# Rotating the tensor engine's per-expert loop in the mixture-of-experts stage, with a padded size table and a new code alignment

A Trainium2 kernel in raw Bass, reviewed for correctness before it was run.

## The reference

~~~python
import jax, jax.numpy as jnp
from jax import lax
import numpy as np
D_MODEL = 1024
BATCH = 1
SEQ = 1024
DEPTH = 1
D_MIX = D_MODEL
CONV_WIDTH = D_MIX // 2
CONV_K = 3
RWKV_WIDTH = D_MIX - CONV_WIDTH
RWKV_HEAD = 64
RWKV_HEADS = RWKV_WIDTH // RWKV_HEAD
LORA_DECAY = 64
LORA_ICLR = 64
LORA_GATE = 128
RWKV_COLS = 3 * RWKV_WIDTH + LORA_DECAY + LORA_ICLR + LORA_GATE
IN_COLS = 3 * CONV_WIDTH + RWKV_COLS
N_EXPERTS = 32
TOP_K = 4
D_FF = D_MODEL
SWIGLU_LIMIT = 7.0
SWIGLU_ALPHA = 1.702
EXPERT_BLOCK = 128
RMS_EPS = 1e-5
GN_EPS = 64e-5
kernel_name = "hybrid_shortconv_rwkv7_moe_block"
def rms_norm(x, w):
    xf = x.astype(jnp.float32)
    y = xf * lax.rsqrt(jnp.mean(xf * xf, axis=-1, keepdims=True) + RMS_EPS)
    return (y * w.astype(jnp.float32)).astype(x.dtype)
def token_shift(p, mu):
    prev = jnp.pad(p, ((0, 0), (1, 0), (0, 0)))[:, :-1]
    return p + (prev - p) * mu
def causal_dwconv(u, w):
    S = u.shape[1]
    up = jnp.pad(u, ((0, 0), (CONV_K - 1, 0), (0, 0)))
    y = w[0] * up[:, 0:S]
    for j in range(1, CONV_K):
        y = y + w[j] * up[:, j:j + S]
    return y
def rwkv7_scan(r, w, k, v, a, b):
    Bsz, S, H, N = r.shape
    def step(state, inp):
        r_t, w_t, k_t, v_t, a_t, b_t = inp
        sa = jnp.einsum('bhij,bhj->bhi', state, a_t)
        state = (state * w_t[:, :, None, :]
                 + sa[..., :, None] * b_t[..., None, :]
                 + v_t[..., :, None] * k_t[..., None, :])
        y_t = jnp.einsum('bhij,bhj->bhi', state, r_t)
        return state, y_t
    xs = (jnp.moveaxis(r, 1, 0), jnp.moveaxis(w, 1, 0), jnp.moveaxis(k, 1, 0),
          jnp.moveaxis(v, 1, 0), jnp.moveaxis(a, 1, 0), jnp.moveaxis(b, 1, 0))
    s0 = jnp.zeros((Bsz, H, N, N), jnp.float32)
    _, ys = lax.scan(step, s0, xs)
    return jnp.moveaxis(ys, 0, 1)
def hybrid_mixer(xn, w_in, conv_w, mu_shift, w0, w_decay_up, a0, w_iclr_up, w_gate_up,
                 k_k, k_a, r_k, ln_x_w, ln_x_b, w_out):
    f32 = jnp.float32
    Bsz, S, _ = xn.shape
    H, N = RWKV_HEADS, RWKV_HEAD
    p = xn @ w_in
    c_b, c_c, c_h, p_rwkv = jnp.split(p, [CONV_WIDTH, 2 * CONV_WIDTH, 3 * CONV_WIDTH], axis=-1)
    y_conv = c_b * causal_dwconv(c_c * c_h, conv_w)
    q = token_shift(p_rwkv, mu_shift)
    o1 = 3 * RWKV_WIDTH
    r, k, v, d_w, d_a, d_g = jnp.split(
        q, [RWKV_WIDTH, 2 * RWKV_WIDTH, o1, o1 + LORA_DECAY, o1 + LORA_DECAY + LORA_ICLR], axis=-1)
    w_log = -jax.nn.softplus(-(w0 + jnp.tanh(d_w) @ w_decay_up).astype(f32)) - 0.5
    decay = jnp.exp(-jnp.exp(w_log))
    iclr = jax.nn.sigmoid((a0 + d_a @ w_iclr_up).astype(f32))
    g = jax.nn.sigmoid(d_g) @ w_gate_up
    def heads(t):
        return t.astype(f32).reshape(Bsz, S, H, N)
    r, k, v, decay, iclr = heads(r), heads(k), heads(v), heads(decay), heads(iclr)
    kk = k * k_k.astype(f32).reshape(H, N)
    kk = kk / jnp.maximum(jnp.linalg.norm(kk, axis=-1, keepdims=True), 1e-12)
    k = k * (1.0 + (iclr - 1.0) * k_a.astype(f32).reshape(H, N))
    y = rwkv7_scan(r, decay, k, v, -kk, kk * iclr)
    mean = jnp.mean(y, axis=-1, keepdims=True)
    var = jnp.mean(jnp.square(y - mean), axis=-1, keepdims=True)
    y = ((y - mean) * lax.rsqrt(var + GN_EPS) * ln_x_w.astype(f32).reshape(H, N)
         + ln_x_b.astype(f32).reshape(H, N))
    y = y + jnp.sum(r * k * r_k.astype(f32), axis=-1, keepdims=True) * v
    y_rwkv = y.reshape(Bsz, S, RWKV_WIDTH).astype(xn.dtype) * g
    return jnp.concatenate([y_conv, y_rwkv], axis=-1) @ w_out
def moe_ffn(xn, router_w, router_b, gu_w, gu_b, dn_w, dn_b):
    f32 = jnp.float32
    Bsz, S, D = xn.shape
    T = Bsz * S
    xt = xn.reshape(T, D)
    logits = xt.astype(f32) @ router_w.astype(f32) + router_b.astype(f32)
    top_vals, top_idx = lax.top_k(logits, TOP_K)
    gates = jax.nn.softmax(top_vals, axis=-1)
    n_pairs = T * TOP_K
    flat_e = top_idx.reshape(-1).astype(jnp.int32)
    flat_tok = jnp.arange(n_pairs, dtype=jnp.int32) // TOP_K
    flat_g = gates.reshape(-1)
    order = jnp.argsort(flat_e)
    se = flat_e[order]
    counts = jnp.bincount(flat_e, length=N_EXPERTS)
    starts = jnp.cumsum(counts) - counts
    pcounts = (counts + EXPERT_BLOCK - 1) // EXPERT_BLOCK * EXPERT_BLOCK
    pends = jnp.cumsum(pcounts)
    pstarts = pends - pcounts
    dest = pstarts[se] + (jnp.arange(n_pairs, dtype=jnp.int32) - starts[se])
    n_rows = -(-n_pairs // EXPERT_BLOCK) * EXPERT_BLOCK + N_EXPERTS * EXPERT_BLOCK
    n_blocks = n_rows // EXPERT_BLOCK
    row_tok = jnp.zeros((n_rows,), jnp.int32).at[dest].set(flat_tok[order])
    row_gate = jnp.zeros((n_rows,), f32).at[dest].set(flat_g[order])
    blk_e = jnp.minimum(
        jnp.searchsorted(pends, jnp.arange(n_blocks, dtype=jnp.int32) * EXPERT_BLOCK, side='right'),
        N_EXPERTS - 1).astype(jnp.int32)
    xs = xt[row_tok].reshape(n_blocks, EXPERT_BLOCK, D)
    def expert_block(args):
        xb, e = args
        h = xb @ gu_w[e] + gu_b[e]
        x_glu = jnp.minimum(h[:, 0::2], SWIGLU_LIMIT)
        x_lin = jnp.clip(h[:, 1::2], -SWIGLU_LIMIT, SWIGLU_LIMIT)
        act = x_glu * jax.nn.sigmoid(SWIGLU_ALPHA * x_glu) * (x_lin + 1.0)
        return act @ dn_w[e] + dn_b[e]
    yb = lax.map(expert_block, (xs, blk_e)).reshape(n_rows, D)
    contrib = (yb.astype(f32) * row_gate[:, None]).astype(xt.dtype)
    y = jnp.zeros((T, D), xt.dtype).at[row_tok].add(contrib)
    return y.reshape(Bsz, S, D)
def setup_inputs(seed: int = 0) -> dict:
    key = jax.random.key(seed)
    ks = jax.random.split(key, 26)
    f32 = jnp.float32
    L, D, H, N = DEPTH, D_MODEL, RWKV_HEADS, RWKV_HEAD
    def nrm(k, shape, scale):
        return jax.random.normal(k, shape, f32) * scale
    return {
        "x": nrm(ks[0], (BATCH, SEQ, D), 1.0),
        "norm_mix_w": 1.0 + nrm(ks[1], (L, D), 0.02),
        "w_in": nrm(ks[2], (L, D, IN_COLS), D ** -0.5),
        "conv_w": nrm(ks[3], (L, CONV_K, CONV_WIDTH), CONV_K ** -0.5),
        "mu_shift": jax.random.uniform(ks[4], (L, RWKV_COLS), f32, 0.0, 1.0),
        "w0": jax.random.uniform(ks[5], (L, RWKV_WIDTH), f32, -6.0, 1.0),
        "w_decay_up": nrm(ks[6], (L, LORA_DECAY, RWKV_WIDTH), 0.1),
        "a0": nrm(ks[7], (L, RWKV_WIDTH), 0.3),
        "w_iclr_up": nrm(ks[8], (L, LORA_ICLR, RWKV_WIDTH), 0.1),
        "w_gate_up": nrm(ks[9], (L, LORA_GATE, RWKV_WIDTH), LORA_GATE ** -0.5),
        "k_k": 0.85 + nrm(ks[10], (L, RWKV_WIDTH), 0.05),
        "k_a": 1.0 + nrm(ks[11], (L, RWKV_WIDTH), 0.05),
        "r_k": nrm(ks[12], (L, H, N), 0.1),
        "ln_x_w": 1.0 + nrm(ks[13], (L, RWKV_WIDTH), 0.02),
        "ln_x_b": nrm(ks[14], (L, RWKV_WIDTH), 0.02),
        "w_out": nrm(ks[15], (L, D_MIX, D), D_MIX ** -0.5),
        "norm_ffn_w": 1.0 + nrm(ks[16], (L, D), 0.02),
        "router_w": nrm(ks[17], (L, D, N_EXPERTS), D ** -0.5),
        "router_b": nrm(ks[18], (L, N_EXPERTS), 0.01),
        "gu_w": nrm(ks[19], (L, N_EXPERTS, D, 2 * D_FF), D ** -0.5),
        "gu_b": nrm(ks[20], (L, N_EXPERTS, 2 * D_FF), 0.01),
        "dn_w": nrm(ks[21], (L, N_EXPERTS, D_FF, D), D_FF ** -0.5),
        "dn_b": nrm(ks[22], (L, N_EXPERTS, D), 0.01),
        "norm_final_w": 1.0 + nrm(ks[23], (D,), 0.02),
    }
def reference(x, norm_mix_w, w_in, conv_w, mu_shift, w0, w_decay_up, a0, w_iclr_up, w_gate_up,
              k_k, k_a, r_k, ln_x_w, ln_x_b, w_out, norm_ffn_w, router_w, router_b,
              gu_w, gu_b, dn_w, dn_b, norm_final_w):
    h = x
    for l in range(DEPTH):
        h = h + hybrid_mixer(rms_norm(h, norm_mix_w[l]), w_in[l], conv_w[l], mu_shift[l], w0[l],
                             w_decay_up[l], a0[l], w_iclr_up[l], w_gate_up[l], k_k[l], k_a[l],
                             r_k[l], ln_x_w[l], ln_x_b[l], w_out[l])
        h = h + moe_ffn(rms_norm(h, norm_ffn_w[l]), router_w[l], router_b[l],
                        gu_w[l], gu_b[l], dn_w[l], dn_b[l])
    return rms_norm(h, norm_final_w)
_drawn_inputs = setup_inputs
def setup_inputs(seed=0):
    import zlib
    import numpy as np
    out = dict(_drawn_inputs(seed))
    spreads = {}
    factors = {'ln_x_b': 3.048, 'gu_b': 8.0, 'dn_b': 8.0, 'norm_final_w': 2.907}
    for name, (base, spread) in spreads.items():
        noise = np.random.default_rng([zlib.crc32(name.encode()), seed]).standard_normal(out[name].shape)
        drawn = base * np.exp(spread * noise) if base else spread * noise
        out[name] = __import__('jax').numpy.asarray(drawn.astype(out[name].dtype))
    for name, factor in factors.items():
        out[name] = (out[name] * factor).astype(out[name].dtype)
    return out
~~~

## The kernel before

This version passed the check below.

Parts that the change does not touch are left out, as marked.

~~~python
import concourse.bass as bass
from concourse import mybir
from contextlib import ExitStack
import math
import numpy as np
FP = mybir.dt.float32
I32 = mybir.dt.int32
ALU = mybir.AluOpType
ACT = mybir.ActivationFunctionType
AX = mybir.AxisListType
P = 128
T = 1024
D = 1024
KT = D // P
TT = T // P
HALF = 512
CONV = 512
RW = 512
RT = RW // P
N = 64
L = 64
NCH = T // L
LORA = 64
E = 32
TOPK = 4
F = 1024
C = 160
REST = C - P
SIZES = [P, 144, C]
PIECES = P // REST
PW = D // PIECES
ENTRY = 2 + 2 * PIECES
FETCH_BLOCK = 256
ROUNDS = -(-T // C)
LIST = ROUNDS * C
TRASH = C
RMS_EPS = 1e-5
GN_EPS = 64e-5
KAPPA = math.exp(-0.5)
LIMIT = 7.0
ALPHA = 1.702
LEVELS = [2, 4, 8, 16, 32]
MU, W0, A0, KKW, KAW, RKW, LNW, LNB, CVW = 0, 14, 18, 22, 26, 30, 34, 38, 42
NWM = 54
NPRM = NWM + KT
K_ID, K_ONES2, K_MG, K_ID2, K_M1, K_ME, K_M1T = 0, 128, 256, 384, 448, 512, 832
K_MIX = 896
K_TRI, K_ALL, K_EXP = K_MIX, K_MIX + 128, K_MIX + 256
K_POS, K_TOK, K_PIECE = K_MIX + 288, K_MIX + 288 + 2 * P, K_MIX + 288 + 2 * P + 2 * TT
NCONST = K_PIECE + 1
def constants():
# ... lines 52 to 61 left out
    def off(b, row, col):
        return (row // b % 2 == 1) & (col // b == row // b - 1)
    c[:, K_M1:K_M1 + L] = off(1, pl, t)
    for n, b in enumerate(LEVELS):
# ... lines 66 to 75 left out
    c[:, K_PIECE:K_PIECE + 1] = PIECES * 2 * T + p // REST
    return c
def entries(row):
    v = np.zeros(row.shape + (ENTRY,), np.int32)
    v[..., 0] = row
    for g in range(PIECES):
        v[..., 2 + 2 * g] = PIECES * row + g
    return v
class Chain:
    def __init__(self, eng, sem, base=0):
# ... lines 86 to 90 left out
def build(nc, x, w_in_t, prm_d, lora_d, wgate_d, normw_d, w_out, router_w, router_b, gub_d, gu_w, dn_w,
          dn_b, consts_d, list0_d, entry_d, out, conv_d, bonus_d, xn_d, acc_d, list_d):
    ctx = ExitStack()
    with ctx:
        def sem(name):
            return ctx.enter_context(nc.semaphore(name))
        def sb(name, shape, dt=FP):
            return ctx.enter_context(nc.sbuf_tensor(name, shape, dt))
        arena = sb("arena", [P, 196 * 256])
        def at(kb, *shape):
            n = math.prod(shape)
            o = int(kb * 256)
            v = arena[:, o:o + n]
            if len(shape) == 2:
                v = v.rearrange("p (a b) -> p a b", b=shape[1])
            elif len(shape) == 3:
                v = v.rearrange("p (a b c) -> p a b c", b=shape[1], c=shape[2])
            elif len(shape) == 4:
                v = v.rearrange("p (a b c d) -> p a b c d", b=shape[1], c=shape[2], d=shape[3])
            return v
        ps = ctx.enter_context(nc.psum_tensor("ps", [P, 8, HALF], FP))
        cst = sb("cst", [P, K_MIX])
        prm = sb("prm_sb", [P, NPRM])
        omka = sb("omka", [P, RT])
        stat = sb("stat", [P, 3, TT])
        cL = sb("cL", [P, RT, NCH])
        ident = cst[:, K_ID:K_ID + P]
        ones2 = cst[:, K_ONES2:K_ONES2 + P]
# ... lines 119 to 121 left out
        AR = at(0, RT, NCH, 2, L)
        BK = at(32, RT, NCH, 2, L)
        V = at(64, RT, T)
# ... lines 125 to 136 left out
        YF = at(96, RT, T)
        CB = 28
# ... lines 139 to 142 left out
        Vc, Tst, Est, NVs = ([at(128 + CB * s + o, RT, L) for s in range(2)] for o in (22, 23, 24, 25))
        MAt = [at(128 + CB * s + 26, 2, RT, L) for s in range(2)]
        St = [at(184 + s, RT, L) for s in range(2)]
        Sc = at(186, RT, L)
        mixT = at(128, 2 * RT, T)
        bonus_in = at(112, RT, T)
        gn_sq, gn_sd = ([at(64 + 8 * s + o, T) for s in range(2)] for o in (0, 4))
        wgate = at(167, RW)
        centre = sb("centre", [P, P])
        woA, woB = at(80, RT, D), at(176, RT, D)
        h_sb = at(96, TT, D)
        xres = [at(64 + 4 * s, D) for s in range(2)]
        sqj2 = at(72, D)
        xn2 = [at(76, D), at(172, D)]
        xn2T = [at(160 + 4 * s, KT, P) for s in range(2)]
        nw2 = at(168, D)
        rw = at(192, KT, E)
        lg, rk = at(193, E), at(193.125, E)
        hots = [at(193.5 + s * 0.125, E) for s in range(2)]
        prod4 = at(195, TOPK, E)
        hot4 = [at(194 + s * 0.5, TOPK, E) for s in range(2)]
        rb = at(193.875, E)
        cst2 = sb("cst2", [P, NCONST - K_MIX])
        tri, ones, iexp, ipos, itok, ipiece = (cst2[:, a - K_MIX:b - K_MIX] for a, b in (
            (K_TRI, K_ALL), (K_ALL, K_EXP), (K_EXP, K_POS), (K_POS, K_TOK), (K_TOK, K_PIECE), (K_PIECE, NCONST)))
        sel = at(56, TT, 2 * P)
        eoff = sb("eoff", [P, E])
        seen = sb("seen", [P, E])
        topv = sb("topv", [P, TT, 8])
        topi = sb("topi", [P, 8], mybir.dt.uint32)
        topf = sb("topf", [P, TOPK])
        gates = sb("gates", [P, TT, TOPK])
        small = sb("small", [P, 8])
        gneps = sb("gneps", [P, 1])
        spare = sb("spare", [P, 1])
        gsum = sb("gsum", [P, TT])
        slot_f = sb("slot_f", [P, TOPK])
        slot_i = sb("slot_i", [P, TT, TOPK], I32)
        entry = sb("entry", [P, TT, TOPK, ENTRY], I32)
        flags = sb("flags", [P, 8], I32)
        size_f = at(194, ROUNDS, E)
        left = at(193.75, E)
        size_i = sb("size_i", [P, ROUNDS, E + 1], I32)
        stat2 = sb("stat2", [P, 3, TT])
        stat3 = sb("stat3", [P, 3, TT])
        wslot = [at(o, KT, HALF) for o in (0, 16, 32, 64, 80, 96)]
        xg = at(48, D)
        xg2 = at(52, PW)
        xT = at(136, KT, C)
        actT = at(144, KT, C)
        dnb, dnb2 = at(152, D), at(156, PW)
        Yt = at(160, D)
        Y2 = at(164, PW)
        gub = at(168, E * 2 * KT)
        gub1 = at(170, E * 2 * KT)
        gt, lt, sgm = ([at(172 + 2 * k + s, C) for s in range(2)] for k in range(3))
        idx_g = sb("idx_g", [P, 2], I32)
        idx_g2 = sb("idx_g2", [P, 2], I32)
        idx_s = sb("idx_s", [P, 2], I32)
        idx_s2 = sb("idx_s2", [P, 2], I32)
        hf = at(0, TT, D)
        fin = at(32, TT, D)
        nw3 = at(186, D)
        sqj3 = at(68, D)
        GROUP = 2
        GROUPS = TT // GROUP
        s_x = [sem(f"x_then_sums_in{g}") for g in range(4)]
        s_par = sem("params_in")
        s_sq = sem("squares")
        s_ms = sem("mean_square")
        s_rt = sem("root")
        s_xn = sem("x_normalised")
        s_tr = sem("x_transposed")
        s_te = sem("xT_evacuated_act")
        s_tv = sem("xT_evacuated_dve")
        s_w = [sem(f"w_in{k}") for k in range(3)]
        s_pj = sem("projected")
        s_pc = sem("praw_copied")
        s_pu = sem("praw_used")
        s_lo = sem("lora_acts")
        s_pm = sem("prep_products")
        s_sg = sem("sigmoids")
        s_cu = sem("cumulated")
        s_ex = sem("exps")
        s_kk = sem("kk_ready")
# ... lines 228 to 282 left out
        CODE_SHIFT = 32
        SHARED = 6
        NR = 2 + 3 * RT
        def decay_products(i):
            return 8 * i - 2 if i else 0
        def iclr_products(i):
            return 8 * i + 2 if i else 2
        def norm_products(i):
            return 8 * i + 4
        def bonus_products(i):
            return 8 * i + 8 if i < RT - 1 else 8 * i + 6
        def weights_of(e, u):
            src = gu_w[bass.ds(4 * e + u, 1)] if u < 4 else dn_w[bass.ds(2 * e + u - 4, 1)]
            return src.rearrange("a p k n -> (a p) k n")
        def rounds(eng, body):
            body(0)
            eng.wait_ge(s_flag, 1)
            with eng.Fori(1, ROUNDS) as r:
                need = eng.value_load(flags[0:1, bass.ds(r, 1)], min_val=0, max_val=1)
                with eng.If(need > 0):
                    body(r)
        block = ctx.enter_context(nc.Block())
        def ring_pair(n):
            return 2 * (n % 3)
        @block.sync
        def _(sp):
# ... lines 309 to 319 left out
            for j in range(3):
                sp.wait_ge(s_pj, 2 * (NR + j - 2))
                sp.dma_start(win[:, (NR + j) % 3, :], w_in_t[NR + j]).then_inc(s_wcv[j], 16)
            with sp.Fori(1, RT) as i:
                for j in range(3):
                    sp.wait_ge(s_pcv, 6 * i + 2 * j - 4)
                    sp.dma_start(win[:, (NR + j) % 3, :],
                                 w_in_t[bass.ds(NR + 3 * i + j, 1)].rearrange("a p n -> (a p) n")
                                 ).then_inc(s_wcv[j], 16)
            sp.wait_ge(s_z, 2)
            def stage_bkv(c, s):
                sp.dma_start(BKc[s], BK[:, :, bass.ds(c, 1), :, :].rearrange("p r c k t -> p (r c) k t")
                             ).then_inc(s_st[s], 16)
                sp.dma_start(Vc[s], V[:, :, bass.ds(c * L, L)]).then_inc(s_st[s], 16)
            def stage_ar(c, s):
                sp.dma_start(ARc[s], AR[:, :, bass.ds(c, 1), :, :].rearrange("p r c k t -> p (r c) k t")
                             ).then_inc(s_st[s], 16)
            for s in range(2):
# ... lines 338 to 344 left out
            sp.dma_start(woA, w_out[0:RW, :].rearrange("(k p) n -> p k n", p=P)).then_inc(s_wo, 16)
            with sp.Fori(0, NCH // 2 - 1) as it:
                for s in range(2):
                    sp.wait_ge(s_bs, 2 * it + s + 1)
# ... lines 349 to 379 left out
            def bias_in(e):
                row = dn_b[e:e + 1, :] if isinstance(e, int) else dn_b[bass.ds(e, 1), :]
                sp.dma_start(dnb, row.to_broadcast([P, D])).then_inc(s_db, 16)
                for g in range(PIECES):
# ... lines 384 to 395 left out
            def expert_weights(lo, r):
                with sp.Fori(lo, E) as e:
                    for u in range(6):
                        n = r * E + e
                        if u < 4:
                            sp.wait_ge(s_gu, 8 * n + 2 * u - 6)
                        else:
                            sp.wait_ge(s_dn, 3 * n)
                        sp.dma_start(wslot[u], weights_of(e, u)).then_inc(s_wt[u], 16)
                    sp.wait_ge(s_ye, 3 * n + 6)
                    bias_in(e)
            rounds(sp, lambda r: expert_weights(1 if isinstance(r, int) else 0, r))
            sp.wait_ge(s_md, 1)
            for g in range(GROUPS):
# ... lines 410 to 418 left out
        def _(pool):
# ... lines 420 to 429 left out
            for k in range(2):
                pool.wait_ge(s_bo[k], 16 * RT // 2)
            with pool.Fori(0, RT) as i:
                pool.wait_ge(s_cd, 2 * i + 3)
                pool.dma_start(conv_d[bass.ds(i, 1)].rearrange("a p n -> (a p) n"), conv_st[:, 0, :]).then_inc(s_cvo, 16)
                pool.wait_ge(s_cvo, 16 * i + 16)
                pool.sem_inc(s_cvr, 1)
            pool.wait_ge(s_z, 2)
            bd1 = cst[:, K_M1T:K_M1T + L].unsqueeze(1).to_broadcast([P, RT, L])
            i2 = cst[:, K_ID2:K_ID2 + L].unsqueeze(1).to_broadcast([P, RT, L])
            with pool.Fori(0, NCH // 2) as it:
                for s in range(2):
                    pool.wait_ge(s_mt, 2 * it + s + 1)
# ... lines 443 to 462 left out
            def list_in(e, r, big, little, sem_in):
                o = e * LIST + r * C
                pool.dma_start(big[:, :], list_d[bass.ds(o, P), 0:2]).then_inc(sem_in, 16)
                pool.dma_start(little[:, :], list_d[bass.ds(o + P, REST), 2:ENTRY].rearrange("j (g c) -> g j c", c=2)
                               ).then_inc(sem_in, 16)
# ... lines 468 to 518 left out
        def _(act):
# ... lines 520 to 540 left out
            def copy_raw(n):
                for h in range(2):
                    act.wait_ge(s_pj, 2 * n + h + 1 if n >= 2 else 2 * h + n + 1)
                    if h == 0 and n >= 2:
                        act.wait_ge(s_pu, n - 1)
# ... lines 546 to 679 left out
            def expert_act(r):
                copy_xT(r * (E + 1))
                with act.Fori(0, E) as e:
                    n = r * E + e
                    for f in range(KT):
# ... lines 685 to 705 left out
        def _(dve):
            ch = Chain(dve, s_dv)
            nwm = prm[:, NWM:NWM + KT]
            def evacuate_dve(t):
                dve.wait_ge(s_tr, 2 * t + 2)
                src = ps[:, 4 + 2 * (t % 2):6 + 2 * (t % 2), :].rearrange("p b (k t) -> p (b k) t", t=P)
                k = 0 if t % 2 else 4
                nc.vector.tensor_tensor(xnT[:, k:KT, t * P:(t + 1) * P], src[:, k:KT, :],
                                        nwm[:, k:KT].unsqueeze(2).to_broadcast([P, KT - k, P]), ALU.mult
# ... lines 715 to 791 left out
            ch.link(nc.vector.memset(u_cv[:, 0:2], 0.0))
            with dve.Fori(0, RT) as i:
                cc = Chain(dve, s_cds, i * 3)
                w = [prm[:, bass.ds(CVW + i * 3 + j, 1)] for j in range(3)]
                for h in range(2):
                    dve.wait_ge(s_ccp, 2 * i + h + 2)
# ... lines 798 to 821 left out
            i2 = cst[:, K_ID2:K_ID2 + L].unsqueeze(1).to_broadcast([P, RT, L])
            with dve.Fori(0, NCH // 2) as it:
                cc = Chain(dve, s_cst, it * 2)
                for s in range(2):
                    b = 4 * s
                    dve.wait_ge(s_st[s], 48 * it + 48)
                    if s == 0:
                        dve.wait_ge(s_s[1], it + 1)
                    decay = cL[:, :, bass.ds(2 * it + s, 1)].unsqueeze(3).to_broadcast([P, RT, 1, 2 * L])
                    def scale_bk():
                        nc.vector.tensor_tensor(BKs[s].rearrange("p r k t -> p r (k t)").unsqueeze(2),
# ... lines 833 to 845 left out
                    nc.vector.tensor_tensor(Tst[s], Tst[s], i2, ALU.add).then_inc(s_t[s], 1)
                for l in range(len(LEVELS)):
                    me = cst[:, K_ME + l * L:K_ME + (l + 1) * L].unsqueeze(1).to_broadcast([P, RT, L])
                    for s in range(2):
# ... lines 850 to 853 left out
                    for s in range(2):
# ... lines 855 to 861 left out
                        if l:
                            dve.wait_ge(s_tt[s], 5 * it + l)
                        else:
                            dve.wait_ge(s_tt0[s], 2 * it + 2)
                        nc.vector.tensor_tensor(TTst[s], ps[:, b + 1, 0:RT * L].rearrange("p (r i) -> p r i", i=L),
                                                TTst[s], ALU.add).then_inc(s_tt[s], 1)
                for s in range(2):
                    b = 4 * s
                    if s == 0:
                        dve.wait_ge(s_s[1], it + 1)
                    else:
                        dve.wait_ge(s_s[0], it + 2)
                    decay = cL[:, :, bass.ds(2 * it + s, 1)].to_broadcast([P, RT, L])
                    nc.vector.tensor_tensor(Sc, St[s], decay, ALU.mult).then_inc(s_zv, 1)
                    dve.wait_ge(s_sa, 2 * it + s + 1)
                    aq = ps[:, b + 2, 0:RT * L].rearrange("p (r i) -> p r i", i=L)
                    sv = SAV[s].rearrange("p (r h) i -> p r h i", h=2)
                    nc.vector.tensor_copy(sv[lo, :, 0, :], aq[lo]).then_inc(s_sac, 1)
                    dve.wait_ge(s_zv, 2 * it + s + 2)
                    dve.wait_ge(s_sn, 2 * it + s + 1)
                    if s == 1:
                        dve.wait_ge(s_y[0], it + 2)
                    else:
                        dve.wait_ge(s_y[1], it + 1)
                    nc.vector.tensor_tensor(St[1 - s], ps[:, b + 3, 0:RT * L].rearrange("p (r i) -> p r i", i=L),
                                            Sc, ALU.add).then_inc(s_s[s], 1)
            dve.wait_ge(s_pi, 16 * (RT + 2))
            for i in range(RT):
                y = mixT[:, RT + i, :]
                dve.wait_ge(s_sd, i + 1)
                for h in range(2):
                    w = slice(h * HALF, (h + 1) * HALF)
                    last = nc.vector.scalar_tensor_tensor(out=y[:, w], in0=ps[:, 2 * (i % 2) + h, :],
                                                          scalar=prm[:, LNW + i:LNW + i + 1], in1=gn_sd[i % 2][:, w],
                                                          op0=ALU.mult, op1=ALU.mult)
                last.then_inc(s_nm, 1)
                dve.wait_ge(s_nm, i + 1)
                ch.link(nc.vector.scalar_tensor_tensor(out=y, in0=y, scalar=prm[:, LNB + i:LNB + i + 1],
                                                       in1=bonus_in[:, i, :], op0=ALU.add, op1=ALU.add))
                dve.wait_ge(s_gp, 2 * i + 2)
                nc.vector.tensor_tensor(y[:, 0:HALF], y[:, 0:HALF], ps[:, 6, :], ALU.mult)
                nc.vector.tensor_tensor(y[:, HALF:T], y[:, HALF:T], ps[:, 7, :], ALU.mult).then_inc(s_mix, 1)
            dve.wait_ge(s_wo, 16 * (RT + 4))
            nc.vector.memset(size_i[:, :, 0:1], 0)
            nc.vector.tensor_scalar(seen[:, :], iexp, float(LIST), None, ALU.mult)
            ch.link(nc.vector.tensor_scalar(eoff[:, :], iexp, float(LIST), None, ALU.mult))
            def residual(t):
                dve.wait_ge(s_xr[t % 2], 16 * (t // 2 + 1))
                dve.wait_ge(s_op, 2 * t + 2)
                b = 2 * (t % 2)
                nc.vector.tensor_tensor(h_sb[:, t, 0:HALF], ps[:, b, :], xres[t % 2][:, 0:HALF], ALU.add)
                nc.vector.tensor_tensor(h_sb[:, t, HALF:D], ps[:, b + 1, :], xres[t % 2][:, HALF:D],
                                        ALU.add).then_inc(s_h, 1)
            def list_slots(u):
                one_hot = hot4[u % 2]
                dve.wait_ge(s_g4, u + 1)
                ch.link(nc.vector.reciprocal(gsum[:, u:u + 1], gsum[:, u:u + 1]))
                ch.link(nc.vector.tensor_scalar(gates[:, u, :], gates[:, u, :], gsum[:, u:u + 1], None, ALU.mult))
                nc.vector.tensor_copy(entry[:, u, :, :].rearrange("p k (c two) -> p k c two", two=2)[:, :, :, 1].bitcast(FP),
                                      gates[:, u, :].unsqueeze(2).to_broadcast([P, TOPK, PIECES + 1]))
                dve.wait_ge(s_rank, u + 1)
                ch.link(nc.vector.tensor_tensor(rk, ps[:, 7, 0:E], seen[:, :], ALU.add))
                nc.vector.tensor_scalar(sel[:, u, :], ipos, rk[:, 0:1], hots[u % 2][:, 0:1], ALU.is_equal, ALU.mult)
                nc.vector.tensor_tensor(seen[:, :], ps[:, 7, E:2 * E], seen[:, :], ALU.add).then_inc(s_rku, 1)
                ch.link(nc.vector.tensor_tensor(prod4, one_hot, rk.unsqueeze(1).to_broadcast([P, TOPK, E]), ALU.mult))
                ch.link(nc.vector.reduce_sum(slot_f[:, :], prod4, AX.X))
                nc.vector.tensor_copy(slot_i[:, u, :], slot_f[:, :]).then_inc(s_slot, 1)
            for t in range(TT + 2):
                if t < TT:
                    residual(t)
                if t >= 2:
                    list_slots(t - 2)
                if t < TT:
                    dve.wait_ge(s_sq2, t + 1)
                    nc.vector.tensor_scalar(stat2[:, 1, t:t + 1], stat2[:, 0, t:t + 1], 1.0 / D, RMS_EPS,
                                            ALU.mult, ALU.add).then_inc(s_ms2, 1)
                    dve.wait_ge(s_rt2, t + 1)
                    ch.link(nc.vector.reciprocal(stat2[:, 2, t:t + 1], stat2[:, 1, t:t + 1]))
                    if t == 0:
                        dve.wait_ge(s_mi, 3 * 16)
                    if t >= 2:
                        dve.wait_ge(s_xw[t % 2], 16 * (t // 2))
                        dve.wait_ge(s_t2, 2 * t - 2)
                    nc.vector.scalar_tensor_tensor(out=xn2[t % 2], in0=h_sb[:, t, :], scalar=stat2[:, 2, t:t + 1],
                                                   in1=nw2, op0=ALU.mult, op1=ALU.mult).then_inc(s_xn2, 1)
                if 1 <= t <= TT:
# ... lines 948 to 965 left out
            nc.vector.tensor_scalar(flags[:, :], iexp[:, 0:8], float(C), small[:, 1:2], ALU.mult, ALU.is_lt
                                    ).then_inc(s_flag, 1)
            for r in range(ROUNDS):
                ch.link(nc.vector.tensor_scalar(left, seen[:, :], float(-r * C), None, ALU.add))
                ch.link(nc.vector.tensor_scalar(size_f[:, r, :], left, float(SIZES[0]), 1.0, ALU.is_gt, ALU.add))
                for z in SIZES[1:-1]:
                    ch.link(nc.vector.scalar_tensor_tensor(out=size_f[:, r, :], in0=left, scalar=float(z),
                                                           in1=size_f[:, r, :], op0=ALU.is_gt, op1=ALU.add))
            nc.vector.tensor_copy(size_i[:, :, 1:E + 1], size_f).then_inc(s_sz, 1)
            dve.wait_ge(s_mi, 4 * 16)
            ch.link(nc.vector.tensor_scalar(gub1, gub, 1.0, None, ALU.add))
            def expert_dve(r):
                with dve.Fori(0, E) as e:
                    n = r * E + e
                    for f in range(KT):
                        b = f % 2
                        dve.wait_ge(s_gu, 8 * n + f + 1)
                        nc.vector.tensor_scalar(gt[b], ps[:, b, 0:C], gub[:, bass.ds(e * 16 + 2 * f, 1)], LIMIT,
                                                ALU.add, ALU.min).then_inc(s_g1, 1)
                        nc.vector.tensor_scalar(lt[b], ps[:, b, C:2 * C], gub1[:, bass.ds(e * 16 + 2 * f + 1, 1)],
                                                LIMIT + 1, ALU.add, ALU.min).then_inc(s_gd, 1)
                        dve.wait_ge(s_gd, 8 * n + KT + f + 1)
# ... lines 988 to 1013 left out
        def _(pe):
            for _ in range(CODE_SHIFT):
                pe.sem_inc(s_pe_apart, 1)
            def project(slot, bank, h):
                for kt in range(KT):
                    last = nc.tensor.matmul(ps[:, bank + h, :], win[:, slot, kt * P:(kt + 1) * P],
                                            xnT[:, kt, h * HALF:(h + 1) * HALF], start=kt == 0, stop=kt == KT - 1)
                return last
            def tile(n, between=None):
                pe.wait_ge(s_w[n % 3], 16 * (n // 3 + 1))
# ... lines 1024 to 1029 left out
            def bonus(i):
                pe.wait_ge(s_rk, i + 1)
                if i + 1 < RT:
                    pe.wait_ge(s_sg, 4 * (i + 1) + 2)
                else:
                    pe.wait_ge(s_nr, 2 * RT)
                for h in range(2):
# ... lines 1037 to 1071 left out
            for i in range(RT):
                n = 2 + 3 * i
                tile(n, (lambda: norm(i - 1)) if i else None)
                pe.wait_ge(s_lo, 1)
                for h in range(2):
                    if i:
                        pe.wait_ge(s_nr, 2 * i + h - 1)
                    nc.tensor.matmul(ps[:, 6 + h, :], lora[0:LORA, i * P:(i + 1) * P],
                                     tdwa[0:LORA, h * HALF:(h + 1) * HALF], start=True, stop=True).then_inc(s_pm, 1)
                tile(n + 1, (lambda: bonus(i - 1)) if i else None)
                if i:
                    pe.wait_ge(s_bu, i)
# ... lines 1084 to 1088 left out
            def conv_tile(i, j):
                pe.wait_ge(s_wcv[j], 16 * i + 16)
                for h in range(2):
# ... lines 1092 to 1094 left out
                    elif j == 1:
                        pe.wait_ge(s_u, 2 * i + 1)
                    else:
                        pe.wait_ge(s_cd, 2 * i + 1)
                    project((NR + j) % 3, ring_pair(NR + j), h).then_inc(s_pcv, 1)
# ... lines 1100 to 1103 left out
            conv_tile(0, 2)
            with pe.Fori(1, RT) as i:
                for j in range(3):
                    conv_tile(i, j)
# ... lines 1108 to 1111 left out
            pe.wait_ge(s_bu, RT)
            with pe.Fori(0, NCH // 2) as it:
                for s in range(2):
                    b = 4 * s
# ... lines 1116 to 1135 left out
                    last.then_inc(s_m, 1)
                for l in range(len(LEVELS)):
                    for s in range(2):
                        b = 4 * s
# ... lines 1140 to 1167 left out
                    for s in range(2):
                        b = 4 * s
                        if l == 0:
                            pe.wait_ge(s_tt0[s], 2 * it + 2)
                        else:
                            pe.wait_ge(s_tt[s], 5 * it + l)
                        pe.wait_ge(s_e[s], 5 * it + l + 1)
# ... lines 1175 to 1196 left out
                for s in range(2):
# ... lines 1198 to 1200 left out
                    if s == 0:
                        pe.wait_ge(s_s[1], it + 1)
                    else:
                        pe.wait_ge(s_s[0], it + 2)
                    pe.sem_inc(s_pe_apart, 1)
# ... lines 1206 to 1266 left out
            def first_list(u):
                pe.wait_ge(s_rku, u + 1)
                for k in range(2):
                    last = nc.tensor.matmul(ps[:, k, 0:1], sel[:, u, k * P:(k + 1) * P], itok[:, 2 * u + k:2 * u + k + 1],
                                            start=u == 0, stop=u == TT - 1)
                return last
            for t in range(TT + 2):
                u = t - 1
                if t < TT:
                    out_project(t, 0)
                elif t == TT:
                    pe.wait_ge(s_h, TT - 1)
                    for v in range(TT - 2):
                        first_list(v)
                else:
                    first_list(TT - 2)
                if 0 <= u < TT:
# ... lines 1284 to 1311 left out
            first_list(TT - 1).then_inc(s_rank, 1)
            def gate_up(n, m, size):
                for f in range(KT):
                    u = f // 2
# ... lines 1316 to 1319 left out
                    for k in range(2):
                        for kt in range(KT - SHARED if f == KT - 1 and k else KT):
                            if f == 0 and k == 0 and kt in (0, 4):
                                pe.wait_ge(s_xe, 3 * m + (2 if kt == 0 and size == P else 3))
                            o = (f % 2 * 2 + k) * P
                            last = nc.tensor.matmul(ps[:, f % 2, k * C:k * C + size],
                                                    wslot[u][:, kt, o:o + P], xT[:, kt, 0:size],
                                                    start=kt == 0, stop=kt == KT - 1, skip_group_check=f == KT - 1)
                    if f < KT - 1:
                        last.then_inc(s_gu, 1)
            def gate_up_end():
                for kt in range(KT - SHARED, KT):
                    last = nc.tensor.matmul(ps[:, 1, C:2 * C], wslot[3][:, kt, 3 * P:4 * P], xT[:, kt, :],
                                            start=False, stop=kt == KT - 1, skip_group_check=True)
                last.then_inc(s_gu, 1)
            def down_half(n, h):
                pe.wait_ge(s_wt[4 + h], 16 * n + 16)
                pe.wait_ge(s_ye, 3 * n + 4 + 2 * h)
                for ft in range(KT):
                    if h == 0 and ft in (0, KT - 1):
                        pe.wait_ge(s_act, 8 * n + KT + (KT if ft else KT - 1))
                    last = nc.tensor.matmul(ps[:, 2 + h, :], actT[:, ft, 0:P], wslot[4 + h][:, ft, :],
                                            start=ft == 0, stop=ft == KT - 1)
                last.then_inc(s_dn, 1)
            def down_rest(n):
                pe.wait_ge(s_wt[5], 16 * n + 16)
                pe.wait_ge(s_ye, 3 * n + 5)
                for ft in range(KT):
                    for g in range(PIECES):
                        last = nc.tensor.matmul(ps[g * REST:(g + 1) * REST, 6, 0:PW], actT[:, ft, P:C],
                                                wslot[4 + g // 2][:, ft, g % 2 * PW:(g % 2 + 1) * PW],
                                                start=ft == 0, stop=ft == KT - 1, skip_group_check=True)
                last.then_inc(s_dn, 1)
            def transpose_tokens(m):
                pe.wait_ge(s_gx, 32 * m + 32)
                for kt in range(KT):
                    last = nc.tensor.transpose(ps[:, 4 + kt // 4, kt % 4 * P:(kt % 4 + 1) * P], xg[:, kt * P:(kt + 1) * P],
                                               ident)
                    if kt % 4 == 3:
                        last.then_inc(s_xt, 1)
                for k in range(2):
                    last = nc.tensor.transpose(ps[:, 7, k * P:(k + 1) * P], xg2[:, k * P:(k + 1) * P], ident)
                last.then_inc(s_xt, 1)
            def expert_pe(r):
                with pe.Fori(0, E + 1) as turn:
                    n, m = r * E + turn - 1, r * (E + 1) + turn
                    need = pe.value_load(size_i[0:1, r, bass.ds(turn, 1)] if isinstance(r, int) else
                                         size_i[0:1, bass.ds(r, 1), bass.ds(turn, 1)], min_val=0, max_val=len(SIZES))
                    for z in reversed(range(len(SIZES))):
                        with pe.If(need == z + 1):
                            gate_up(n, m, SIZES[z])
                    with pe.If(need > 0):
                        gate_up_end()
                        down_half(n, 0)
                    transpose_tokens(m)
                    with pe.If(need > 1):
                        down_rest(n)
                    with pe.If(need == 1):
                        pe.wait_ge(s_ye, 3 * n + 5)
                        nc.tensor.matmul(ps[0:REST, 6, 0:REST], actT[:, 0, P:C], ident[:, 0:REST], start=True, stop=True
                                         ).then_inc(s_dn, 1)
                    with pe.If(need > 0):
                        down_half(n, 1)
                    pe.wait_ge(s_sz, 1)
                pe.wait_ge(s_xe, 3 * (r + 1) * (E + 1) + 3)
            pe.addr_align(FETCH_BLOCK, offset=20, max_nops=0)
            rounds(pe, expert_pe)
IN_TILES = ([3072, 3200] + [1536 + k * 512 + i * P for i in range(4) for k in range(3)]
            + [[512, 1024, 0][k] + i * P for i in range(4) for k in range(3)])
def kernel(**a):
    import concourse.bacc as _bacc
    from concourse.bass_utils import run_bass_kernel_spmd as _run
    a = {k: np.asarray(v) for k, v in a.items()}
    nc = _bacc.Bacc("TRN2", target_bir_lowering=False, num_devices=1)
    def cols(v):
        return v.reshape(-1, P).T
    conv = a["conv_w"][0].reshape(3, RT, P).transpose(2, 1, 0).reshape(P, 12)
    prm = np.ascontiguousarray(np.concatenate(
        [cols(a["mu_shift"][0]), cols(a["w0"][0]), cols(a["a0"][0]), cols(a["k_k"][0]), cols(a["k_a"][0]),
         cols(a["r_k"][0].reshape(-1)), cols(a["ln_x_w"][0]), cols(a["ln_x_b"][0]), conv,
         cols(a["norm_mix_w"][0])], axis=1))
    w_in = a["w_in"][0]
    w_in_t = np.stack([w_in[:, o:o + P].reshape(KT, P, P).transpose(1, 0, 2).reshape(P, KT * P) for o in IN_TILES])
    rep = lambda v: np.ascontiguousarray(np.broadcast_to(v, (P, v.shape[-1])))
    arrays = {
        "x": a["x"][0],
        "w_in_t": w_in_t,
        "prm": prm,
        "lora": np.concatenate([a["w_decay_up"][0], a["w_iclr_up"][0]]),
        "wgate": a["w_gate_up"][0],
        "normw": np.stack([rep(a["norm_ffn_w"][0]), rep(a["norm_final_w"])]),
        "w_out": a["w_out"][0],
        "router_w": a["router_w"][0],
        "router_b": rep(a["router_b"][0]),
        "gub": np.ascontiguousarray(a["gu_b"][0].reshape(E, KT, P, 2).transpose(2, 0, 1, 3).reshape(P, E * 2 * KT)),
        "gu_w": a["gu_w"][0].reshape(E, KT, P, 4, 2, P, 2).transpose(0, 3, 2, 1, 4, 6, 5).reshape(E * 4, P, KT, HALF),
        "dn_w": a["dn_w"][0].reshape(E, KT, P, 2, HALF).transpose(0, 3, 2, 1, 4).reshape(E * 2, P, KT, HALF),
        "dn_b": a["dn_b"][0],
        "consts": constants(),
        "list0": entries(T + np.arange((E + 1) * LIST) % LIST % C),
        "entry0": np.repeat(entries(np.arange(TT)[None, :] * P + np.arange(P)[:, None])[:, :, None, :], TOPK, axis=2),
    }
    arrays = {k: np.ascontiguousarray(v) for k, v in arrays.items()}
    args = [nc.dram_tensor(n, v.shape, mybir.dt.from_np(v.dtype), kind="ExternalInput").ap()
            for n, v in arrays.items()]
    out = nc.dram_tensor("out", (T, D), FP, kind="ExternalOutput").ap()
    scratch = [("conv_s", (RT, P, T), FP), ("bonus_s", (RT, P, T), FP), ("xn_s", (T, D), FP),
               ("sum_s", (T + TRASH, D), FP), ("list_s", ((E + 1) * LIST, ENTRY), I32)]
    args.append(out)
    args += [nc.dram_tensor(n, s, d, kind="Internal").ap() for n, s, d in scratch]
    build(nc, *args)
    r = _run(nc, [arrays], core_ids=[0])
    return r.results[0]["out"].reshape(1, T, D)
~~~

## The change

The tensor engine's expert loop is rotated so that each trip begins with the first half of the current expert's down projection and ends with the gate/up products of the next expert. The next expert's block size is read at the end of the trip from column `turn + 1`, so the size table gains one zero column that switches off the product after the last expert. Trip zero skips the down projection through `turn > 0`. The loop's start within the instruction fetch block is moved to suit the new body.

~~~diff
--- before.py
+++ after.py
@@ -181,9 +181,9 @@
         entry = sb("entry", [P, TT, TOPK, ENTRY], I32)
         flags = sb("flags", [P, 8], I32)
         size_f = at(194, ROUNDS, E)
         left = at(193.75, E)
-        size_i = sb("size_i", [P, ROUNDS, E + 1], I32)
+        size_i = sb("size_i", [P, ROUNDS, E + 2], I32)
         stat2 = sb("stat2", [P, 3, TT])
         stat3 = sb("stat3", [P, 3, TT])
         wslot = [at(o, KT, HALF) for o in (0, 16, 32, 64, 80, 96)]
         xg = at(48, D)
@@ -901,9 +901,9 @@
                 dve.wait_ge(s_gp, 2 * i + 2)
                 nc.vector.tensor_tensor(y[:, 0:HALF], y[:, 0:HALF], ps[:, 6, :], ALU.mult)
                 nc.vector.tensor_tensor(y[:, HALF:T], y[:, HALF:T], ps[:, 7, :], ALU.mult).then_inc(s_mix, 1)
             dve.wait_ge(s_wo, 16 * (RT + 4))
-            nc.vector.memset(size_i[:, :, 0:1], 0)
+            nc.vector.memset(size_i[:, :, :], 0)
             nc.vector.tensor_scalar(seen[:, :], iexp, float(LIST), None, ALU.mult)
             ch.link(nc.vector.tensor_scalar(eoff[:, :], iexp, float(LIST), None, ALU.mult))
             def residual(t):
                 dve.wait_ge(s_xr[t % 2], 16 * (t // 2 + 1))
@@ -1360,30 +1360,34 @@
                 for k in range(2):
                     last = nc.tensor.transpose(ps[:, 7, k * P:(k + 1) * P], xg2[:, k * P:(k + 1) * P], ident)
                 last.then_inc(s_xt, 1)
             def expert_pe(r):
+                def size_at(e):
+                    return pe.value_load(size_i[0:1, r, bass.ds(e, 1)] if isinstance(r, int) else
+                                         size_i[0:1, bass.ds(r, 1), bass.ds(e, 1)], min_val=0, max_val=len(SIZES))
                 with pe.Fori(0, E + 1) as turn:
                     n, m = r * E + turn - 1, r * (E + 1) + turn
-                    need = pe.value_load(size_i[0:1, r, bass.ds(turn, 1)] if isinstance(r, int) else
-                                         size_i[0:1, bass.ds(r, 1), bass.ds(turn, 1)], min_val=0, max_val=len(SIZES))
-                    for z in reversed(range(len(SIZES))):
-                        with pe.If(need == z + 1):
-                            gate_up(n, m, SIZES[z])
-                    with pe.If(need > 0):
-                        gate_up_end()
+                    with pe.If(turn > 0):
                         down_half(n, 0)
+                    size = size_at(turn)
                     transpose_tokens(m)
-                    with pe.If(need > 1):
+                    with pe.If(size > 1):
                         down_rest(n)
-                    with pe.If(need == 1):
+                    with pe.If(size == 1):
                         pe.wait_ge(s_ye, 3 * n + 5)
                         nc.tensor.matmul(ps[0:REST, 6, 0:REST], actT[:, 0, P:C], ident[:, 0:REST], start=True, stop=True
                                          ).then_inc(s_dn, 1)
-                    with pe.If(need > 0):
+                    with pe.If(turn > 0):
                         down_half(n, 1)
                     pe.wait_ge(s_sz, 1)
+                    need = size_at(turn + 1)
+                    for z in reversed(range(len(SIZES))):
+                        with pe.If(need == z + 1):
+                            gate_up(n + 1, m + 1, SIZES[z])
+                    with pe.If(need > 0):
+                        gate_up_end()
                 pe.wait_ge(s_xe, 3 * (r + 1) * (E + 1) + 3)
-            pe.addr_align(FETCH_BLOCK, offset=20, max_nops=0)
+            pe.addr_align(FETCH_BLOCK, offset=240, max_nops=0)
             rounds(pe, expert_pe)
 IN_TILES = ([3072, 3200] + [1536 + k * 512 + i * P for i in range(4) for k in range(3)]
             + [[512, 1024, 0][k] + i * P for i in range(4) for k in range(3)])
 def kernel(**a):
~~~

## The check

The check is the build for the chip, then a run in the instruction-level simulator with its race detector on. The run must end, and the outputs must be finite and agree with the reference within bounds. The ways it can end:

A. it passes
B. a data race: two accesses to the same memory (SBUF, PSUM or DRAM) that nothing orders, a PSUM bank conflict among them
C. a semaphore race: a wait that different increments can meet, or an increment or clear that is not ordered with a wait and can change what the wait sees
D. deadlock or hang: instructions wait on each other for ever, whether the build finds the cycle, the simulator stops, or the run times out
E. NaN or inf turns up in an output or on the way
F. wrong values: finite, but they differ from the reference by more than the check allows
G. a read of memory that was never written or still holds another tile's data, or an access out of bounds
H. the build refuses the kernel: no space, an operand or instruction that the hardware rules do not allow, or a check of the builder such as low-precision accumulation
I. the chip stops the program with an error

## The review, before the run

**Order of PE work (highest risk).** Write T for the transposes, GU for gate/up, and D0, R and D1 for the down parts.
- The old trips gave T(0) | GU(0) D0(0) T(1) R(0) D1(0) | GU(1) and so on, ending with T(E) R(E-1) D1(E-1).
- The new trips give T(0) GU(0) | D0(0) T(1) R(0) D1(0) GU(1) | and so on, ending with D0(E-1) T(E) R(E-1) D1(E-1).
- The linear order is identical. Only the loop edge moves.

**Arguments.** `gate_up(n + 1, m + 1, ...)` at trip `turn` equals the old `gate_up(n, m, ...)` at `turn + 1`. Both `n` and `m` are linear in `turn` with step 1. All waits on `s_wt`, `s_xe`, `s_ye`, `s_act` and `s_gx` therefore see the same targets at the same points. The increments of `s_gu`, `s_dn` and `s_xt` also keep their counts.

**Guards.** The old guard `need > 0` became `turn > 0`. These agree only if every real expert has size at least 1. `size_f` is `is_gt` plus 1.0, so its values lie in 1..3 in every round, even for an empty list. Column 0 is zero, so trip 0 runs neither `down_rest` nor the small filler matmul.

**Last trip.** At `turn = E`, `size_at(turn + 1)` reads column 33 of a table now `E + 2 = 34` wide, so it is in bounds. `memset(size_i[:, :, :], 0)` zeroes it and the copy into `1:E + 1` leaves it alone. Neither a 33rd expert's product nor `gate_up_end` runs.

**size_i: writers and readers.**
- DVE memsets the table before routing begins and overwrites columns 1..32 with the copy that raises `s_sz`. Both are on one engine, with many linked waits between them.
- In round 0, trip 0, PE reads column 0 before `wait_ge(s_sz, 1)`. The later copy does not touch that column. The memset precedes DVE increments that PE has already awaited, such as `s_rku` in `first_list`.
- The first read of column 1 now falls in trip 0, but directly after `pe.wait_ge(s_sz, 1)`.

**PSUM.**
- Banks 4, 5 and 7: `transpose_tokens(m)` has no wait of its own on `s_xe`. It is protected because GU for the preceding expert waits on `s_xe` at `3 * m + 3`. That GU is still earlier on PE, now in the previous trip.
- Across rounds, the closing `s_xe` wait still protects T of the next round.
- Banks 0 and 1 hold GU, 2 and 3 hold the down halves, and 6 holds the rest. Their order and waits are unchanged, including the split final accumulation before `gate_up_end`.

**Negative values.** `n` is -1 at trip 0 of round 0. Unshifted, it appears only in skipped blocks, as before, and 16n+16 is still 0 there.

**Registers and values.** `size` is consumed before `need` is loaded, so their lifetimes do not overlap. `need` no longer spans the whole body.

**Space.** `size_i` grows by 28 bytes per partition. The visible tensors come to about 10.3 KB plus the 196 KiB arena. The Trainium skill's SBUF page gives roughly 208 KiB usable, which leaves over 1 KB.

**Numerics.** No arithmetic or accumulation order changes.

**Least trusted place.** This is `pe.addr_align(FETCH_BLOCK, offset=240, max_nops=0)`. PE code before it is unchanged, so a call that merely asserted the current address could not accept both 20 and 240. A movable offset with no nops suggests that it places the code and skips the gap. The offset is below 256, and no semaphore or datum depends on it. A build refusal here is the main residual risk.

Chances: A 90%, B 2%, C 1%, D 2%, E 0.5%, F 1%, G 1%, H 2%, I 0.5%.

Forecast: A.

## The result

The version passed the check.

## An earlier try

An earlier version of this change read memory that it had not written, or went out of bounds:

~~~text
RuntimeError: Attempt to read data for sbuf tensor size_i (id: 28) accessed memory that's uninitialized
~~~

From that version to this one:

~~~diff
--- before.py
+++ after.py
@@ -896,19 +896,19 @@
                                                           op0=ALU.mult, op1=ALU.mult)
                 last.then_inc(s_nm, 1)
                 dve.wait_ge(s_nm, i + 1)
                 ch.link(nc.vector.scalar_tensor_tensor(out=y, in0=y, scalar=prm[:, LNB + i:LNB + i + 1],
                                                        in1=bonus_in[:, i, :], op0=ALU.add, op1=ALU.add))
                 dve.wait_ge(s_gp, 2 * i + 2)
                 nc.vector.tensor_tensor(y[:, 0:HALF], y[:, 0:HALF], ps[:, 6, :], ALU.mult)
                 nc.vector.tensor_tensor(y[:, HALF:T], y[:, HALF:T], ps[:, 7, :], ALU.mult).then_inc(s_mix, 1)
             dve.wait_ge(s_wo, 16 * (RT + 4))
-            nc.vector.memset(size_i[:, :, 0:1], 0)
+            nc.vector.memset(size_i[:, :, :], 0)
             nc.vector.tensor_scalar(seen[:, :], iexp, float(LIST), None, ALU.mult)
             ch.link(nc.vector.tensor_scalar(eoff[:, :], iexp, float(LIST), None, ALU.mult))
             def residual(t):
                 dve.wait_ge(s_xr[t % 2], 16 * (t // 2 + 1))
                 dve.wait_ge(s_op, 2 * t + 2)
                 b = 2 * (t % 2)
                 nc.vector.tensor_tensor(h_sb[:, t, 0:HALF], ps[:, b, :], xres[t % 2][:, 0:HALF], ALU.add)
                 nc.vector.tensor_tensor(h_sb[:, t, HALF:D], ps[:, b + 1, :], xres[t % 2][:, HALF:D],
                                         ALU.add).then_inc(s_h, 1)
@@ -1380,19 +1380,19 @@
                         down_half(n, 1)
                     pe.wait_ge(s_sz, 1)
                     need = size_at(turn + 1)
                     for z in reversed(range(len(SIZES))):
                         with pe.If(need == z + 1):
                             gate_up(n + 1, m + 1, SIZES[z])
                     with pe.If(need > 0):
                         gate_up_end()
                 pe.wait_ge(s_xe, 3 * (r + 1) * (E + 1) + 3)
-            pe.addr_align(FETCH_BLOCK, offset=20, max_nops=0)
+            pe.addr_align(FETCH_BLOCK, offset=240, max_nops=0)
             rounds(pe, expert_pe)
 IN_TILES = ([3072, 3200] + [1536 + k * 512 + i * P for i in range(4) for k in range(3)]
             + [[512, 1024, 0][k] + i * P for i in range(4) for k in range(3)])
 def kernel(**a):
     import concourse.bacc as _bacc
     from concourse.bass_utils import run_bass_kernel_spmd as _run
     a = {k: np.asarray(v) for k, v in a.items()}
     nc = _bacc.Bacc("TRN2", target_bir_lowering=False, num_devices=1)
     def cols(v):
~~~

## Which parts matter

Each of these was run through the same check:

- the change without its part at lines 185 to 185 (from `size_i = sb("size_i", [P, ROUNDS, E + 1], I32)`) of the kernel before: was refused by the build ("IndexError: For AP AP { tensor: Py(0x7f1692b2e200), offset: Int(0), ap: BoxedI64Pairs([[231, 128], [33, 7], [1, 33]]), const_val: None, runtime_checks: RuntimeChecks(None), dep_tracking_offset: None }, index DynSlice(start=RuntimeValue(val=BinaryOp(left=RuntimeValue(val=RegisterHandles(handles=(RegisterHandle(name="PE_PE_expert_pe_fori_4683_i_snap_4686", engine=PE),)), min_val=0, max_val=32, guaranteed_mod_val=0, out_of_modulus=1), right=RuntimeValue(val=1, min_val=1, max_val=1, guaranteed_mod_val=0, out_of_modulus=1), op=add), min_val=1, max_val=33, gua")
- the change without its part at lines 905 to 905 (from `nc.vector.memset(size_i[:, :, 0:1], 0)`) of the kernel before: read memory that it had not written, or went out of bounds ("RuntimeError: Attempt to read data for sbuf tensor size_i (id: 28) accessed memory that's uninitialized")

## Why

**The order of work on the tensor engine does not change.** Call the transposes T, the gate/up products GU, and the down parts D0, R and D1.
- The old trips ran GU, D0, T, R, D1.
- The new trips run D0, T, R, D1, GU, with GU for the next expert.
- Written out as one line, both give T(0) GU(0) D0(0) T(1) R(0) D1(0) GU(1) and so on. Only the loop edge moves.

**The arguments follow the shift.** `gate_up(n + 1, m + 1, SIZES[z])` at `turn` has expert `r * E + turn` and batch `r * (E + 1) + turn + 1`. The old call had the same pair at `turn + 1`. The waits on `s_xe`, `s_wt` and `s_ye` therefore ask for the same totals at the same place. Passing `n, m` unshifted would ask `s_xe` for three too few, which would let GU start before its `xT` is evacuated (not run).

**The transpose banks stay protected.** `transpose_tokens(m)` waits only for `s_gx`. From trip 1 of a round on, its banks are free because the GU before it, now at the end of the previous trip, has waited for `s_xe` to reach `3 * m + 3` with the current trip's `m`. The closing `pe.wait_ge(s_xe, 3 * (r + 1) * (E + 1) + 3)` covers the first T of the next round.

**The guards agree.** D0 and D1 now run under `turn > 0` instead of `need > 0`. That is equal because column 0 holds zero and `size_f` is `ALU.is_gt, ALU.add` with 1.0, so every real expert has a size from 1 to 3. Without the added 1.0, an empty expert would skip GU and still enter D0 (not run).

**The look-ahead needs a 34th column, and it must be written.** `turn` runs from 0 to 32, so `size_at(turn + 1)` reads columns 1 to 33. The old table had columns 0 to 32.
- With the old shape, the build refused the kernel. Its message shows the pattern `[[231, 128], [33, 7], [1, 33]]` and an index with `max_val=33`.
- With the new shape but the old memset, column 33 has no writer. `size_i[:, :, 0:1]` writes column 0 and `size_i[:, :, 1:E + 1]` writes columns 1 to 32. The run stopped on an uninitialised read of `size_i`.
- `memset(size_i[:, :, :], 0)` gives column 33 a writer. The zero also makes every `need == z + 1` and `need > 0` false in the last trip, so no GU runs for an expert that does not exist.

**The table is ready when it is read.**
- Column 0 is read in trip 0 of round 0 before `s_sz` is awaited. The memset stands ahead of the `s_rku` increments on DVE, and PE has already waited for those in `first_list`.
- Column 1 is read in that trip after `pe.wait_ge(s_sz, 1)`, which the copy of the sizes raises. Moving the look-ahead above that wait would read column 1 before the copy is known to have landed (not run).
- The wider memset now overlaps that copy. Both are DVE instructions, with many linked waits between them, and the race detector raised nothing.

**What the runs settle.** The earlier try differs from the passing version in the memset and in the alignment offset. The run with only the memset put back kept offset 240 and also read unwritten memory, so the memset is the part that mattered. The earlier try reached the simulator with offset 20 and the passing version with 240, so the new loop builds with either.

**What is not settled.** The new loop with the wide memset and offset 20 was not run, and nothing shown says whether 240 is the faster choice.

## On a chip

The pass does not show whether the rotated loop or the new offset saves time. The Trainium skill's page on advanced engine details gives an instruction cache of few lines, each of 256 instructions, which makes the placement of a loop a question of speed, but no timing on a chip is shown.

## The review in hindsight

The forecast was right. The deciding step was "At `turn = E`, `size_at(turn + 1)` reads column 33 of a table now `E + 2 = 34` wide", followed by the check that the full memset zeroes that column and the copy leaves it alone. The two runs with a part left out failed at exactly these two points: the width at the build, and the memset in the simulator.

The equality of `turn > 0` and the old guard was also closed by a line, the `is_gt` plus 1.0.

The place named as least trusted was `addr_align`. The review argued that the call could not be a mere assertion of the current address. The earlier try supports this: it built with offset 20 on the same new loop, and the final version built with 240. Column 33 was the more fragile place, although the review did close it.

## What to carry to other kernels

When a loop is rotated so that it reads an entry for the next trip, count the index on the last trip and check two things separately: that the table is wide enough, and that some instruction writes the extra entry. Widening the table without writing the new column turned a refusal by the build into a read of unwritten memory. Check also that the value in the extra entry switches off the work for the trip that does not exist.
